# A change to a kernel

A Trainium2 kernel in raw Bass. Each change is traced through the code before it is run; then its result is given, and at the end why.

## The inputs

From the reference program:

~~~python
D_MODEL = 2048
BATCH = 1
SEQ = 256
DEPTH = 1
HEAD_DIM = 64
SWA_HEADS = 16
SWA_KV_HEADS = 2
SWA_WINDOW = 128
DSA_HEADS = 8
DSA_KV_RANK = 128
IDX_HEADS = 8
IDX_DIM = 64
DSA_TOPK_MAX = 256
QBLOCK = 128
RET_HEADS = 8
RET_CHUNK = 128
A_WIDTH = SWA_HEADS * HEAD_DIM
B_WIDTH = DSA_HEADS * HEAD_DIM
C_WIDTH = RET_HEADS * HEAD_DIM
MIX_WIDTH = A_WIDTH + B_WIDTH + C_WIDTH
MIX_COLS = (
    A_WIDTH, SWA_KV_HEADS * HEAD_DIM, SWA_KV_HEADS * HEAD_DIM,
    B_WIDTH, DSA_KV_RANK, IDX_HEADS * IDX_DIM, IDX_DIM, IDX_HEADS,
    C_WIDTH, C_WIDTH, C_WIDTH, C_WIDTH,
)
MIX_IN_WIDTH = sum(MIX_COLS)
MIX_SPLITS = [int(v) for v in np.cumsum(MIX_COLS)[:-1]]
D_FF = 5504
N_MOD = 9
EPS = 1e-6
kernel_name = "hymba_style_swa_dsa_retention_macaron"
_drawn_inputs = setup_inputs
def setup_inputs(seed: int = 0) -> dict:
    key = jax.random.key(seed)
    ks = jax.random.split(key, 17)
    f32 = jnp.float32
    nrm = lambda k, shp, sc: jax.random.normal(k, shp, f32) * sc
    return {
        "x": nrm(ks[0], (BATCH, SEQ, D_MODEL), 1.0),
        "c": nrm(ks[1], (BATCH, D_MODEL), 1.0),
        "ada_w": nrm(ks[2], (DEPTH, D_MODEL, N_MOD * D_MODEL), 0.5 * D_MODEL ** -0.5),
        "ada_b": nrm(ks[3], (DEPTH, N_MOD * D_MODEL), 0.01),
        "norm_g": 1.0 + nrm(ks[4], (DEPTH, 6, D_MODEL), 0.05),
        "ffn1_w_in": nrm(ks[5], (DEPTH, D_MODEL, 2 * D_FF), D_MODEL ** -0.5),
        "ffn1_w_out": nrm(ks[6], (DEPTH, D_FF, D_MODEL), D_FF ** -0.5),
        "ffn2_w_in": nrm(ks[7], (DEPTH, D_MODEL, 2 * D_FF), D_MODEL ** -0.5),
        "ffn2_w_out": nrm(ks[8], (DEPTH, D_FF, D_MODEL), D_FF ** -0.5),
        "mix_w_in": nrm(ks[9], (DEPTH, D_MODEL, MIX_IN_WIDTH), D_MODEL ** -0.5),
        "mix_w_out": nrm(ks[10], (DEPTH, MIX_WIDTH, D_MODEL), MIX_WIDTH ** -0.5),
        "swa_sinks": nrm(ks[11], (DEPTH, SWA_HEADS), 1.0),
        "dsa_kv_norm": 1.0 + nrm(ks[12], (DEPTH, DSA_KV_RANK), 0.05),
        "dsa_w_uk": nrm(ks[13], (DEPTH, DSA_KV_RANK, DSA_HEADS, HEAD_DIM), DSA_KV_RANK ** -0.5),
        "dsa_w_uv": nrm(ks[14], (DEPTH, DSA_KV_RANK, DSA_HEADS, HEAD_DIM), DSA_KV_RANK ** -0.5),
        "ret_norm": 1.0 + nrm(ks[15], (DEPTH, C_WIDTH), 0.05),
    }
def setup_inputs(seed=0):
    import zlib
    import numpy as np
    out = dict(_drawn_inputs(seed))
    spreads = {}
    factors = {}
    for name, (base, spread) in spreads.items():
        noise = np.random.default_rng([zlib.crc32(name.encode()), seed]).standard_normal(out[name].shape)
        drawn = base * np.exp(spread * noise) if base else spread * noise
        out[name] = __import__('jax').numpy.asarray(drawn.astype(out[name].dtype))
    for name, factor in factors.items():
        out[name] = (out[name] * factor).astype(out[name].dtype)
    return out
~~~

## The kernel

This version passes the check below. Parts that the changes do not touch are left out, as marked.

~~~python
from contextlib import ExitStack
import numpy as np
import concourse.bass as bass
from concourse import mybir
ALU = mybir.AluOpType
ACT = mybir.ActivationFunctionType
F32 = mybir.dt.float32
F32R = mybir.dt.float32r
AX_X = mybir.AxisListType.X
P = 128
SEQ, D, DFF = 256, 2048, 5504
TILES = SEQ // P
KD = D // P
NB = 512
HD = 64
A_HEADS, A_KV, B_HEADS, C_HEADS = 16, 2, 8, 8
KV_RANK = 128
# ... lines 18 to 24 left out
FBLOCKS = -(-DFF // NB)
# ... lines 26 to 35 left out
G_FFN = (0, FFN_GROUPS + PBLOCKS + 4)
G_IN = FFN_GROUPS
G_OUT = G_IN + PBLOCKS
Y_FFN = (0, 4 * FBLOCKS + 16)
Y_OUT = 4 * FBLOCKS
STRIP_CHUNKS = ((0, 4), (4, 4), (8, 4), (12, 4))
STRIPS = len(STRIP_CHUNKS)
OPENING = 5
KEPT = 3
BLOCK_COLS = (0, DFF, NB, DFF + NB, 2 * NB)
STRIP_UNITS = 2 * OPENING
STRIP_TILES = [2 * n for _, n in STRIP_CHUNKS]
# ... lines 48 to 50 left out
ADA_FFN1, ADA_FFN2 = 0, 6 * KD
UNIT_FFN1 = [11 * a // 5 for a in range(6 * KD)]
UNIT_FFN2 = [16 + 8 * a for a in range(KD)]
def first_count(s, i):
    return sum(STRIP_TILES[:s]) + i + 1
def block_of(s, i):
# ... lines 57 to 62 stand in the diff
    eng.wait_ge(sem, value)
def build(nc, x_in, c_in, ada_w, ada_b, norm_g, f1_in, f1_out, f2_in, f2_out, m_in, m_out, sinks_in,
          kvn_in, uk_in, uv_in, rn_in, consts, out):
    ctx = ExitStack()
    with ctx:
        def sb(name, shape, dt=F32):
            return ctx.enter_context(nc.sbuf_tensor(name, shape, dt))
        def sem(name):
            return ctx.enter_context(nc.semaphore(name))
        x_sb = sb("x_sb", [P, TILES, D])
        xT_hi = sb("xT_hi", [P, KD, SEQ], F32R)
        xT_lo = sb("xT_lo", [P, KD, SEQ], F32R)
        w_raw = sb("w_raw", [P, 4, 4, NB])
        w_hi = sb("w_hi", [P, 4, 2, NB], F32R)
        w_lo = sb("w_lo", [P, 4, 2, NB], F32R)
# ... lines 78 to 84 left out
        acc = arena[:, 0:4 * D].rearrange("p (m d) -> p m d", m=4)
# ... lines 86 to 91 left out
        first_slots = [ada_raw_slot(0), ada_raw_slot(1), acc[:, 0, :], acc[:, 3, :]]
        ident = sb("ident", [P, P])
        ones = sb("ones", [P, P])
# ... lines 95 to 98 left out
        spare = sb("spare", [P, 4 * SEQ])
        small_rows, more_rows, mod_rows = spare[0:7 * KD, 0:P], spare[0:2 * KD, P:2 * P], spare[0:KD, 2 * P:3 * P]
        cond = sb("cond", [P, KD])
# ... lines 102 to 130 left out
        pT = ta[:, 1536:2304].rearrange("p (b n) -> p b n", b=2)
        vpad = ta[:, 2304:2944].rearrange("p (t n) -> p t n", t=TILES)
        ckvT = ta[:, 3072:3328]
        ckv = ta[:, 3328:3584].rearrange("p (t n) -> p t n", t=TILES)
# ... lines 135 to 138 left out
        kpad = [spare[:, 0:SEQ], ta[:, 3584:3840], ty[:, 512:768], ty[:, 768:1024], ty[:, 2816:3072],
                spare[:, SEQ:2 * SEQ], spare[:, 2 * SEQ:3 * SEQ], spare[:, 3 * SEQ:4 * SEQ]]
        qlat_halves = (ty[:, 1024:2048], ty[:, 3072:4096])
        kdup = ty[:, 2048:2816].rearrange("p (t s n) -> p t s n", t=TILES, s=3)
        rw = ty[:, 2048:2816].rearrange("p (b n) -> p b n", b=2)
        o_raw = junk.rearrange("p (c n) -> p c n", n=SEQ)
        w_uv = work[:, 6144:6656]
        pick = work[:, 6656:7040]
        gpost = acc[:, 2, :]
# ... lines 148 to 162 stand in the diff
        ps_u = ctx.enter_context(nc.psum_tensor("ps_u", [P, 2, NB], F32))
        ps_t = ctx.enter_context(nc.psum_tensor("ps_t", [P, 2, NB], F32))
        ps_y = ctx.enter_context(nc.psum_tensor("ps_y", [P, 2, NB], F32))
        banks = [q[:, i, :] for q in (ps_g, ps_u, ps_t, ps_y) for i in range(2)]
        w_landed = [sem(f"w_landed{s}") for s in range(4)]
        ada_landed = [sem(f"ada_landed{s}") for s in range(4)]
        ada_later = [sem(f"ada_later{s}") for s in range(2)]
        cond_landed, c_landed, x_landed, const_landed = sem("cond_landed"), sem("c_landed"), sem("x_landed"), sem("const_landed")
        cond_raw, xn_first, partial_saved = sem("cond_raw"), sem("xn_first"), sem("partial_saved")
# ... lines 172 to 181 left out
        hi_done, lo_done, pe_used = sem("hi_done"), sem("lo_done"), sem("pe_used")
        ada_done = sem("ada_done")
        silu_done, h_done = sem("silu_done"), sem("h_done")
        ht_done, ht_hi_done, ht_lo_done = sem("ht_done"), sem("ht_hi_done"), sem("ht_lo_done")
        y_added, y_gated, proj_done = sem("y_added"), sem("y_gated"), sem("proj_done")
        cols_done, modcol_done = sem("cols_done"), sem("modcol_done")
# ... lines 188 to 198 left out
        pt_done, pt_copied, pv_done = sem("pt_done"), sem("pt_copied"), sem("pv_done")
# ... lines 200 to 211 left out
        LOGITS_AT, RET_AT, ROUND_AT = 21, 71, 35
# ... lines 213 to 219 left out
        def value_at(h):
            return head_at(h | 1 if h < A_HEADS else h) + 6
# ... lines 222 to 254 left out
        def xt_part(b, t):
            bank, col = (ps_t, ps_y)[t][:, b // 2, :], (b % 2) * 2 * P
# ... lines 257 to 265 left out
        def _(sp):
            def load_group(g, src_of):
                for s in range(4):
                    dst, src = src_of(s)
# ... lines 270 to 305 left out
            def first_tile(s, i):
                chunk, width = STRIP_CHUNKS[s][0] * P, STRIP_CHUNKS[s][1] * P
# ... lines 308 to 313 left out
            def first_weights(s, i):
                q, col, chunk = OPENING * s + i, BLOCK_COLS[block_of(s, i)], STRIP_CHUNKS[s][0]
# ... lines 316 to 319 left out
            for s in range(STRIPS):
                more = s + 1 < STRIPS
# ... lines 322 to 337 left out
            def load_parts(g, part):
                for s in range(4):
                    sp.wait_ge(lo_done, 8 * g - 8 + 2 * s + 2)
                    at = 0
# ... lines 342 to 369 left out
        def _(pool):
# ... lines 371 to 412 left out
            for t in range(TILES):
                for n in range(3):
                    nc.gpsimd.memset(vpad[:, t, 2 * n * HD:(2 * n + 1) * HD], 0.0).then_inc(pads_zero, 1)
# ... lines 416 to 425 left out
        def _(act):
# ... lines 427 to 430 left out
            for n in range(3):
                act.dma_start(small_rows[n * KD:(n + 1) * KD, :], norm_g[0, 2 * n].rearrange("(k p) -> k p", p=P)).then_inc(c_landed, 16)
            act.dma_start(small_rows[3 * KD:5 * KD, :], ada_b[0, 0:2 * D].rearrange("(k p) -> k p", p=P)).then_inc(c_landed, 16)
            act.dma_start(small_rows[5 * KD:7 * KD, :], ada_b[0, 3 * D:5 * D].rearrange("(k p) -> k p", p=P)).then_inc(c_landed, 16)
            act.dma_start(more_rows[:, :], ada_b[0, 6 * D:8 * D].rearrange("(k p) -> k p", p=P)).then_inc(c_landed, 16)
            act.wait_ge(cond_raw, 1)
            nc.scalar.activation(cond[:, :], ps_y[:, 1, 0:KD], ACT.Silu).then_inc(cond_ready, 1)
# ... lines 438 to 442 left out
            def hi_group(g, chunks, width, hooks=None, units=range(8)):
                for u in units:
                    s, hf = divmod(u, 2)
# ... lines 446 to 449 left out
                    nc.scalar.activation(w_hi[:, u % 4, 0:n, 0:width],
                                         w_raw[:, s, 2 * hf:2 * hf + n, 0:width],
                                         ACT.Copy).then_inc(hi_done, 3 if g in EARLY_GROUPS and u == 2 else 1)
                    for h in (hooks or {}).get(u, ()):
                        h()
            def early_high(g):
                def f():
                    act.wait_ge(w_landed[0], landed(g, 0))
                    act.wait_ge(pe_used, 8 * g - 8)
                    for u in range(2):
                        nc.scalar.activation(early_weights(g, u)[0], w_raw[:, 0, 2 * u:2 * u + 2, :], ACT.Copy).then_inc(early_hi, 1)
                return f
            def gate_high(n, pos, half):
                def f():
                    gate_free(act, n)
                    act.wait_ge(gate_scaled, n + 1)
                    cols = slice(half * D // 2, (half + 1) * D // 2)
                    nc.scalar.activation(gate_parts(n)[0][:, cols], acc[:, pos, cols], ACT.Copy).then_inc(gate_hi_done, 1)
                return f
            def silu_of(j, g, width):
                def f():
                    act.wait_ge(pe_used, 8 * g + 8)
                    need(act, h_done, j)
                    nc.scalar.activation(silu[:, :, 0:width], ps_g[:, :, 0:width], ACT.Silu).then_inc(silu_done, 1)
                return f
# ... lines 475 to 482 stand in the diff
                                         ACT.Copy).then_inc(ht_hi_done, 1)
                return f
            def ffn_act(f):
                g0, j0 = G_FFN[f], f * FBLOCKS
                if f == 1:
                    hi_group(g0 + 1, 4, NB, {2: [silu_of(j0, g0, NB)]})
                def hidden(j, g, width, third=None):
                    first, second = {}, {2: [silu_of(j0 + j, g, width)], 3: [ht_hi(j0 + j - 1, 4)]}
                    hi_group(g, 4, width, first)
                    hi_group(g + 1, 4, width, second)
# ... lines 493 to 513 left out
            def x_square(n, t, hf):
                act.wait_ge(x_new, 4 * (n - 1) + 2 * t + hf + 1)
                part = slice(hf * 1024, (hf + 1) * 1024)
                nc.scalar.activation(yacc[:, t, part], x_sb[:, t, part], ACT.Square, accum_out=ssx[:, t, hf:hf + 1]).then_inc(xsq_done, 1)
            def first_xt_hi(b):
                act.wait_ge(modcol_done, 1 + [chunk + n > 2 * b for chunk, n in STRIP_CHUNKS].index(True))
                for c in range(2):
                    k = 2 * b + c
                    ins = nc.scalar.activation(xT_raw[:, k, :], xT_raw[:, k, :], ACT.Identity, bias=modcol[:, 0, 1, k:k + 1],
                                               scale=modcol[:, 0, 0, k:k + 1])
                link(ins)
                nc.scalar.activation(xT_hi[:, 2 * b:2 * b + 2, :], xT_raw[:, 2 * b:2 * b + 2, :], ACT.Copy).then_inc(xt_hi_done, 1)
# ... lines 526 to 531 left out
            def xt_hi_part(n, b, t):
                if b == 0 and t == 0:
                    act.wait_ge(modcol_done, STRIPS + 2 * n)
                    act.wait_ge(ysq_done, SQ_PART * n)
                act.wait_ge(xt_done, 8 * n + 2 * t + b // 2 + 1)
                raw = raw_part(b, t)
                scaled(n, b, raw, xt_part(b, t), P)
                nc.scalar.activation(xT_hi[:, 2 * b:2 * b + 2, t * P:(t + 1) * P], raw.rearrange("p (c n) -> p c n", n=P),
                                     ACT.Copy).then_inc(xt_hi_done, 1)
            def xt_hi_pair(n, b):
# ... lines 542 to 544 left out
                nc.scalar.activation(xT_hi[:, 2 * b:2 * b + 2, :], raw_pair(b).rearrange("p (c n) -> p c n", n=SEQ),
                                     ACT.Copy).then_inc(xt_hi_done, 1)
# ... lines 547 to 580 left out
            nc.scalar.activation(gpre[:, :, :], ps_y[:, 0, 0:3 * KD].rearrange("p (n k) -> p n k", k=KD), ACT.Copy)
            nc.scalar.activation(bias1[:, :, :], ps_y[:, 0, 3 * KD:9 * KD].rearrange("p (n k) -> p n k", k=KD), ACT.Copy).then_inc(cond_ready, 1)
            act.wait_ge(rstd_ready, 1)
            for t in range(TILES):
                nc.scalar.activation(yacc[:, t, :], x_sb[:, t, :], ACT.Copy, scale=rstd[:, 2 + t:3 + t]).then_inc(xn_first, 1)
            for b in range(8):
                act.wait_ge(xt_done, b + 1 if b < 4 else 8)
                nc.scalar.activation(xT_raw[:, 2 * b:2 * b + 2, :], banks[b].rearrange("p (c n) -> p c n", n=SEQ), ACT.Copy).then_inc(xt_copied, 1)
            act.wait_ge(xt_copied, 8)
            def first_hi(v):
                q, hf = divmod(v, 2)
                if hf == 0:
                    act.wait_ge(w_landed[q % 4], 16 * (q // 4) + 16)
                need(act, pe_used, v - 3)
                nc.scalar.activation(w_hi[:, v % 4, :, :], w_raw[:, q % 4, 2 * hf:2 * hf + 2, :], ACT.Copy).then_inc(hi_done, 1)
# ... lines 596 to 601 stand in the diff
                first_hi(start + 1)
# ... lines 603 to 608 stand in the diff
                    save_partial(s, 0)
                    for i in range(6, STRIP_UNITS):
                        first_hi(start + i)
                    save_partial(s, 1)
            act.wait_ge(pe_used, 8 * OPENING - 8)
            nc.scalar.activation(silu[:, :, :], ps_g[:, :, :], ACT.Silu).then_inc(silu_done, 1)
            for i in range(6, 9):
                first_hi(8 * OPENING - STRIP_UNITS + i)
            act.wait_ge(h_done, 1)
            act.wait_ge(pe_used, 8 * OPENING - 4)
# ... lines 619 to 621 left out
            turn(0, Y_FFN[0] + 4 * FBLOCKS - 4, G_IN, NB)
            def proj_out(b):
                act.wait_ge(pe_used, 8 * (G_IN + b) + 8)
                ps = (ps_g, ps_u)[b % 2]
                if b == 0:
                    act.wait_ge(ada_done, ada_total(5))
# ... lines 628 to 642 left out
                if b == 7:
                    act.wait_ge(s_done, s_count("head", A_HEADS - 1))
                    nc.scalar.activation(cv, ps[:, :, :], ACT.Copy).then_inc(proj_done, 1)
                elif b == 8:
                    nc.scalar.activation(cgate, ps[:, :, :], ACT.Silu).then_inc(proj_done, 1)
                else:
                    nc.scalar.activation(stage[:, b % 2, :, 0:PWIDTH[b]], ps[:, :, 0:PWIDTH[b]], ACT.Copy).then_inc(proj_done, 1)
# ... lines 650 to 654 left out
            def misc_copy(kind, i):
# ... lines 656 to 659 left out
                if kind in ("k", "uk", "ck"):
                    if (kind, i) == ("uk", 0):
                        act.wait_ge(s_done, s_count("index", B_HEADS - 1))
                    if (kind, i) == ("ck", 0):
                        act.wait_ge(s_done, s_count("head", A_HEADS - 1))
                    first = 2 * i + (4 if kind == "uk" else 0)
                    nc.scalar.activation(kpad[first][key_half(0), :], src[key_half(0), :], ACT.Copy)
                    nc.scalar.activation(kpad[first + 1][key_half(1), :], src[key_half(1), :], ACT.Copy).then_inc(misc_copied, 1)
                    return
                if kind == "ckv":
                    dst = ckvT
                elif kind == "ql":
                    dst = qlatT(i)
                else:
                    dst = {"iq": iqT, "aq": qT_a, "bq": qT_b, "cq": cqT}[kind][:, i, :]
# ... lines 675 to 704 left out
            def split_hi(q):
# ... lines 706 to 708 left out
                dst = hT_hi[:, 2 * q:2 * q + 2, :] if q < 2 else xT_hi[:, 2 * q:2 * q + 2, :]
# ... lines 710 to 763 left out
        def _(dve):
# ... lines 765 to 769 left out
            def lo_group(g, chunks, width, hooks=None, units=range(8)):
                for u in units:
                    s, hf = divmod(u, 2)
                    n = min(2, chunks - 2 * hf)
                    dve.wait_ge(hi_done, 8 * g + u + 1)
                    nc.vector.tensor_tensor(w_lo[:, u % 4, 0:n, 0:width], w_raw[:, s, 2 * hf:2 * hf + n, 0:width],
                                            w_hi[:, u % 4, 0:n, 0:width].bitcast(F32),
                                            ALU.subtract).then_inc(lo_done, 3 if g in EARLY_GROUPS and u == 2 else 1)
# ... lines 778 to 781 left out
            def early_low(g):
                def f():
                    for u in range(2):
                        dve.wait_ge(early_hi, 2 * EARLY_GROUPS.index(g) + u + 1)
                        hi, lo = early_weights(g, u)
                        nc.vector.tensor_tensor(lo, w_raw[:, 0, 2 * u:2 * u + 2, :], hi.bitcast(F32), ALU.subtract).then_inc(early_lo, 1)
                return f
            def ada_unit(a):
                (mod, pos), k = MODS_LATER[a // KD], a % KD
                dve.wait_ge(ada_later[a % 2], 16 * (a // 2) + 16)
                dve.wait_ge(ada_done, ADA_PRE + a)
                if k == 0:
                    if mod == 3:
                        dve.wait_ge(cols_done, STRIPS)
# ... lines 796 to 806 left out
                ins.then_inc(ada_done, 1)
            def y_add(g, idx, n, fresh=False, pairs=(ps_y, ps_t)):
                def f():
                    dve.wait_ge(pe_used, 8 * g + 2 * n + 2)
                    need(dve, y_added, idx)
# ... lines 812 to 817 left out
            def h_mul(j, g, width, used=None, ps=ps_u):
                def f():
                    dve.wait_ge(silu_done, j + 1)
                    dve.wait_ge(pe_used, 8 * g + 8 if used is None else used)
                    need(dve, ht_done, j)
                    nc.vector.tensor_tensor(hbuf[:, :, 0:width], ps[:, :, 0:width], silu[:, :, 0:width],
                                            ALU.mult).then_inc(h_done, 1)
                return f
# ... lines 826 to 833 stand in the diff
                                            hi[:, 0:chunks, :].bitcast(F32), ALU.subtract).then_inc(ht_lo_done, 1)
                return f
            def turn_hidden(j, rows):
                def f():
                    if rows == 0:
# ... lines 839 to 845 stand in the diff
                return f
            def column_sums(i, half):
                def f():
                    n, scale = 1 + i // 2, i % 2
                    dve.wait_ge(turned_done, 2 * i + half + 1)
                    sums = modcol[:, n, 1 - scale, half * KD // 2:(half + 1) * KD // 2]
                    ins = nc.vector.reduce_sum(sums, ps_y[:, :, :].rearrange("p b (c n) -> p (b c) n", n=P), AX_X)
# ... lines 853 to 856 left out
                    ins = nc.vector.tensor_tensor(modcol[:, n, 1 - scale, :], modcol[:, n, 1 - scale, :], bias1[:, 2 + i, :], ALU.add)
                    if scale:
# ... lines 859 to 862 left out
            def gate_gain(n, pos, weight):
                def f():
                    dve.wait_ge(gpost_landed, 16 * n + 16)
                    dve.wait_ge(ada_done, ada_total((2, 5, 8)[n]))
                    nc.vector.scalar_tensor_tensor(acc[:, pos, :], acc[:, pos, :], weight, gpost, ALU.mult, ALU.mult).then_inc(gate_scaled, 1)
                return f
            def gate_low(n, pos, half):
                def f():
                    dve.wait_ge(gate_hi_done, 2 * n + half + 1)
                    hi, lo = gate_parts(n)
                    cols = slice(half * D // 2, (half + 1) * D // 2)
                    nc.vector.tensor_tensor(lo[:, cols], acc[:, pos, cols], hi[:, cols].bitcast(F32), ALU.subtract).then_inc(gate_lo_done, 1)
                return f
            def ffn_dve(f):
                g0, j0, y0 = G_FFN[f], f * FBLOCKS, Y_FFN[f]
                if f == 1:
                    lo_group(g0 + 1, 4, NB)
                def hidden(j, g, width):
                    parts = [{}, {}, {}]
                    if f == 0 and j in ROWS_AT:
                        parts[0][6] = [column_sums(ROWS_AT.index(j), 0)]
# ... lines 884 to 890 stand in the diff
                    if j == FBLOCKS - 1:
                        parts[0].setdefault(4, []).append(gate_gain(2 * f, 1 if f == 0 else 3, 0.5))
                    if j == FBLOCKS - 1:
                        for half in range(2):
                            parts[2].setdefault(5 + 2 * half, []).append(gate_low(2 * f, 1 if f == 0 else 3, half))
                    parts[2].setdefault(2, []).append(h_mul(j0 + j, g + 1, width))
# ... lines 897 to 901 left out
                if f == 1:
                    lo_group(g0 + 2, 4, NB, {2: [h_mul(j0, g0 + 1, NB)], **{4 + rows: [turn_hidden(j0, rows)] for rows in range(P // BLOCK)}})
                    lo_group(g0 + 3, 4, NB, {4: [ht_lo(j0, 4)]})
                    lo_group(g0 + 4, 4, NB, {2: [h_mul(j0 + 1, g0 + 3, NB)], 4: [y_add(g0 + 4, y0, 0, True)], 6: [y_add(g0 + 4, y0 + 1, 1, True)]})
                else:
                    lo_group(g0 + 5, 4, NB, {1: [h_mul(1, 0, NB, 8 * OPENING - 2, ps_y), ht_lo(0, 4)],
# ... lines 908 to 912 left out
                last = FBLOCKS - 1
# ... lines 914 to 921 left out
            def turn(n, rows, g, y0, gn, width, pairs=(ps_y, ps_t)):
# ... lines 923 to 935 left out
                def last_add(b, t):
# ... lines 937 to 939 left out
                    else:
                        dve.wait_ge(pe_used, 8 * g + 2 * b + 2)
# ... lines 942 to 944 left out
                def variance(col, parts):
                    link(nc.vector.reduce_sum(ss[:, col:col + 1], parts, AX_X))
                    nc.vector.tensor_scalar(ss[:, col:col + 1], ss[:, col:col + 1], 1.0 / D, EPS, ALU.mult, ALU.add).then_inc(var_ready, 1)
# ... lines 948 to 960 left out
                def xt_rest(b, t=None):
                    dve.wait_ge(xt_hi_done, xt_count(p, b, t))
                    if t is None:
                        lo, hi, raw = xT_lo[:, 2 * b:2 * b + 2, :], xT_hi[:, 2 * b:2 * b + 2, :], raw_pair(b).rearrange("p (c n) -> p c n", n=SEQ)
                    else:
                        rows = slice(t * P, (t + 1) * P)
                        lo, hi, raw = xT_lo[:, 2 * b:2 * b + 2, rows], xT_hi[:, 2 * b:2 * b + 2, rows], raw_part(b, t).rearrange("p (c n) -> p c n", n=P)
# ... lines 968 to 1018 left out
            sums_at = {}
            def first_ada(s, i):
                width = STRIP_CHUNKS[s][1] * P
                depth = D // 2 // width
                dve.wait_ge(ada_landed[i % 4], 32 * ((first_count(s, i) - 1) // 4) + 32)
                for k in range(depth):
                    part = (even, odd)[k % 2][:, s % 2, :, 0:width]
                    raw = first_slots[i % 4].rearrange("p (m k n) -> p m k n", m=2, k=depth)[:, :, k, :]
                    weight = cond[:, depth * i + k:depth * i + k + 1]
                    if i == 0 and k < 2:
                        ins = nc.vector.tensor_scalar(part, raw, weight, None, ALU.mult)
                    else:
                        dve.wait_ge(*sums_at[k % 2])
                        ins = nc.vector.scalar_tensor_tensor(part, raw, weight, part, ALU.mult, ALU.add)
                    if k == depth - 1:
                        ins.then_inc(ada_done, 1)
                        sums_at[k % 2] = (ada_done, first_count(s, i))
                    else:
                        ins.then_inc(dve_chain, 1)
                        chain[0] += 1
                        sums_at[k % 2] = (dve_chain, chain[0])
            def first_lo(v):
                q, hf = divmod(v, 2)
                dve.wait_ge(hi_done, v + 1)
                nc.vector.tensor_tensor(w_lo[:, v % 4, :, :], w_raw[:, q % 4, 2 * hf:2 * hf + 2, :], w_hi[:, v % 4, :, :].bitcast(F32),
                                        ALU.subtract).then_inc(lo_done, 1)
            def first_columns(s):
                dve.wait_ge(cols_done, s + 1)
# ... lines 1047 to 1052 left out
            def first_xt_lo(b):
                dve.wait_ge(xt_hi_done, b + 1)
                nc.vector.tensor_tensor(xT_lo[:, 2 * b:2 * b + 2, :], xT_raw[:, 2 * b:2 * b + 2, :],
                                        xT_hi[:, 2 * b:2 * b + 2, :].bitcast(F32), ALU.subtract).then_inc(xt_lo_done, 1)
            dve.wait_ge(cond_ready, 1)
            first_ada(0, 0)
            first_ada(0, 1)
# ... lines 1060 to 1062 left out
            for i in range(2, STRIP_TILES[0]):
                first_ada(0, i)
            dve.wait_ge(cond_ready, 2)
            for s in range(STRIPS):
                start, more = STRIP_UNITS * s, s + 1 < STRIPS
                first_lo(start)
# ... lines 1069 to 1075 stand in the diff
                if more:
                    first_ada(s + 1, 1)
                first_lo(start + 3)
                first_lo(start + 4)
                if not more:
# ... lines 1081 to 1085 left out
                    continue
                first_ada(s + 1, 2)
                first_lo(start + 5)
                first_lo(start + 6)
                first_ada(s + 1, 3)
# ... lines 1091 to 1098 left out
            def key_columns():
                dve.wait_ge(proj_done, 2)
                for n_, a in enumerate((0, HD, 3 * P)):
                    for dup in range(2):
                        last = nc.vector.tensor_copy(kdup[:, :, n_, dup * HD:(dup + 1) * HD], stage[:, 1, :, a:a + HD])
                last.then_inc(kdup_done, 1)
# ... lines 1105 to 1110 left out
            def latents():
                dve.wait_ge(rstd_ready, norms[0])
                for t in range(TILES):
                    last = nc.vector.scalar_tensor_tensor(ckv[:, t, :], stage[:, 0, t, 0:KV_RANK], rstd[:, 4 + t:5 + t],
                                                          kvg[:, :], ALU.mult, ALU.mult)
                last.then_inc(ckv_ready, 1)
            def index_mask():
                nc.vector.tensor_scalar(pick, dist_b[:, :], 0.1 * BIG, -1e37, ALU.is_ge, ALU.mult)
            def index_score(h):
                dve.wait_ge(s_done, s_count("index", h))
                ps, part = ps_t[:, h % 2, :], rw[:, h % 2, :]
# ... lines 1122 to 1124 left out
                nc.vector.tensor_scalar(part[:, P:3 * P], ps[:, P:3 * P], 0.0, iws[:, 1, h:h + 1], ALU.max, ALU.mult).then_inc(s_used, 1)
                dve.wait_ge(s_used, s_count("index", h))
                link(nc.vector.tensor_tensor(pick, pick, part, ALU.add))
            def top_round():
                for t in range(TILES):
                    keys = slice(0, P) if t == 0 else slice(P, 3 * P)
                    last = nc.vector.max(top8[:, t, :], pick[:, keys])
                link(last)
                for t in range(TILES):
                    keys = slice(0, P) if t == 0 else slice(P, 3 * P)
                    last = nc.vector.match_replace(pick[:, keys], top8[:, t, :], pick[:, keys], -3e38)
# ... lines 1136 to 1160 left out
            def split_lo(q):
                dve.wait_ge(o_hi_done, q + 1)
                hi, lo = (hT_hi, hT_lo) if q < 2 else (xT_hi, xT_lo)
# ... lines 1164 to 1258 left out
        def _(pe):
            def half_unit(a_hi, a_lo, chunk0, b, n, width, o, t, first, last_unit):
                rows = slice(t * P, (t + 1) * P)
# ... lines 1262 to 1268 left out
            def high_first_half(n, g, b, t, width, o):
                rows = slice(t * P, (t + 1) * P)
                hi, lo = early_weights(g, b) if b < 2 else (w_hi[:, b, :, :], w_lo[:, b, :, :])
# ... lines 1272 to 1311 left out
            def transpose_h(j, chunks, y_before, ps=ps_t):
                pe.wait_ge(h_done, j + 1)
                need(pe, y_added, y_before)
                for c in range(chunks):
                    for t in range(TILES):
                        col = (c % 2) * SEQ + t * P
# ... lines 1318 to 1333 left out
            def gate_rows(n, pairs=(ps_g, ps_u)):
                hi, lo = gate_parts(n)
# ... lines 1336 to 1342 left out
            def warm(n, ps):
                for _ in range(n):
                    nc.tensor.matmul(ps[:, 0, 0:P], ident[:, :], ident[:, :], start=True, stop=True)
# ... lines 1346 to 1362 left out
            def first_group(n, g, width, ps, ps_warm):
# ... lines 1364 to 1368 left out
                for t in range(TILES):
                    for b in range(4):
# ... lines 1371 to 1378 left out
                        if t == 1:
                            ins.then_inc(pe_used, 1)
                            x_pair(n, 4 + b)
                for b in range(4, 8):
                    pe.wait_ge(lo_done, 8 * g + b + 1)
                    pe.wait_ge(xt_lo_done, xt_count(n, b))
                    unit(xT_hi, xT_lo, 2 * b, b % 4, 2, width, lambda t: ps[:, t, 0:width], False, b == 7).then_inc(pe_used, 1)
            def ffn_pe(f):
                g0, j0, y0 = G_FFN[f], f * FBLOCKS, Y_FFN[f]
                if f == 1:
                    in_group(g0 + 1, NB, ps_u)
                def hidden(j, g, width):
                    need(pe, silu_done, j0 + j)
                    hooks = {}
# ... lines 1393 to 1399 stand in the diff
                    pe.wait_ge(ht_lo_done, j0 + j)
                    if f == 0 and j in ROWS_AT:
                        pe.wait_ge(sums_ready, 2 * ROWS_AT.index(j) + 2)
                    out_group(g + 2, hT_hi, hT_lo, 0, 4, y0 + 4 * (j - 1), range(0, 2))
                    if j == FBLOCKS - 1:
                        pe.wait_ge(silu_done, j0 + j + 1)
                        transpose_h(j0 + j, TAIL // P, 0, ps_g)
                    out_group(g + 2, hT_hi, hT_lo, 0, 4, y0 + 4 * (j - 1), range(2, 4))
                if f == 0:
                    def second_transpose():
                        transpose_h(1, 4, y0 + 4)
                    pe.wait_ge(ht_lo_done, 1)
# ... lines 1412 to 1414 left out
                    pe.wait_ge(ht_lo_done, 2)
# ... lines 1416 to 1420 left out
                last = FBLOCKS - 1
                hidden(last, g0 + 5 + 3 * LOOP, TAIL)
                pe.wait_ge(ht_lo_done, j0 + FBLOCKS)
# ... lines 1424 to 1429 left out
            nc.tensor.transpose(ps_y[:, 1, 0:KD], mod_rows[:, :], ident[0:KD, 0:KD]).then_inc(cond_raw, 1)
            pe.wait_ge(c_landed, 16 * 6)
            nc.tensor.transpose(ps_y[:, 0, 0:7 * KD], small_rows[:, :], ident[0:7 * KD, 0:7 * KD])
            nc.tensor.transpose(ps_y[:, 0, 7 * KD:9 * KD], more_rows[:, :], ident[0:2 * KD, 0:2 * KD]).then_inc(small_done, 1)
            warm(50, ps_g)
            pe.wait_ge(cond_ready, 2)
            for t in range(TILES):
                pe.wait_ge(xn_first, t + 1)
                for k in range(KD):
                    ins = nc.tensor.transpose(banks[k // 2][:, (k % 2) * SEQ + t * P:(k % 2) * SEQ + (t + 1) * P],
                                              yacc[:, t, k * P:(k + 1) * P], ident[:, :])
                    if t == 1 and k % 2:
                        ins.then_inc(xt_done, 1)
            pe.wait_ge(consts_set, 1)
# ... lines 1444 to 1469 stand in the diff
                    for c in range(2):
                        k, rows = 2 * pair + c, slice(t * P, (t + 1) * P)
                        nc.tensor.matmul(ps[:, t, :], xT_hi[:, k, rows], w_hi[:, v % 4, c, :], start=k == 0, stop=False)
                        nc.tensor.matmul(ps[:, t, :], xT_hi[:, k, rows], w_lo[:, v % 4, c, :], start=False, stop=False)
                pe.wait_ge(xt_lo_done, pair + 1)
                for t in range(TILES):
                    for c in range(2):
                        k, rows = 2 * pair + c, slice(t * P, (t + 1) * P)
                        ins = nc.tensor.matmul(ps[:, t, :], xT_lo[:, k, rows], w_hi[:, v % 4, c, :], start=False, stop=stop and c == 1)
                ins.then_inc(pe_used, 1)
            def take_partial(e, ps):
# ... lines 1481 to 1499 stand in the diff
                            pe.wait_ge(silu_done, 2)
                            transpose_h(0, 4, 0)
                        else:
# ... lines 1503 to 1515 stand in the diff
                    pe.wait_ge(xt_lo_done, pair + 1)
                    unit(xT_hi, xT_lo, 2 * pair, v % 4, 2, NB, lambda t: ps[:, t, :], v // STRIP_UNITS == 0 and hf == 0,
                         pair == KD // 2 - 1 if b < KEPT else hf == 1).then_inc(pe_used, 1)
            ffn_pe(0)
            first_group(1, G_IN, NB, ps_g, ps_g)
# ... lines 1521 to 1523 left out
            def scores_free(count):
                need(pe, s_used, min(count - 2, B_HEADS + HEADS))
                need(pe, r_decayed, count - 2 - B_HEADS - HEADS)
            def pair_scores(pair):
                for bank, first, second in pair:
                    nc.tensor.matmul(bank[:, 0:first[1].shape[1]], first[0], first[1], start=True, stop=True)
                for bank, first, second in pair:
                    nc.tensor.matmul(bank[:, first[1].shape[1]:3 * P], second[0], second[1], start=True, stop=True).then_inc(s_done, 1)
            def index_logits(q):
# ... lines 1533 to 1536 left out
                pair = []
                for i in range(2):
                    rows, keys = key_half(i), kpad[4 + i]
                    pair.append((ps_t[:, i, :], (iqT[rows, q, 0:P], keys[rows, 0:P]), (iqT[rows, q, P:SEQ], keys[rows, :])))
                pair_scores(pair)
            def key_scores(q):
                scores_free(s_count("head", 2 * q + 1))
                pe.wait_ge(misc_copied, misc_count("aq", q))
                pair = []
                for i in range(2):
                    rows, keys = key_half(i), kpad[2 * (2 * q // (A_HEADS // A_KV)) + i]
                    pair.append((ps_t[:, i, :], (qT_a[rows, q, 0:P], keys[rows, 0:P]), (qT_a[rows, q, P:SEQ], keys[rows, :])))
                pair_scores(pair)
            def head_scores(h):
                scores_free(s_count("head", h))
                bank = ps_t[:, (s_count("head", h) - 1) % 2, :]
                pe.wait_ge(misc_copied, misc_count("ql", h - A_HEADS))
                ins = two_tiles(bank, lambda t: qlatT(h - A_HEADS)[:, t * P:(t + 1) * P], ckvT)
                ins.then_inc(s_done, 1)
            def head_transposes(h):
                need(pe, pt_copied, h)
                pe.wait_ge(p_ready, h + 1)
                for c in range(3):
                    ins = nc.tensor.transpose(ps_y[:, 0, c * P:(c + 1) * P], pr[:, h % 2, c * P:(c + 1) * P], ident[:, :])
                ins.then_inc(pt_done, 1)
            def values_bank(u):
                miscs, pairs, latents = copies_before(u)
# ... lines 1564 to 1578 stand in the diff
                if h == 0:
                    pe.wait_ge(tab_landed, 16 * 2)
                nc.tensor.matmul(ps_y[:, 1, SEQ:2 * SEQ], w_uv[:, h // 2 * P:(h // 2 + 1) * P], olatT,
                                 start=True, stop=True).then_inc(uv_done, 1)
            def misc(kind, i, at):
                out = ps_y[:, 1, SEQ:2 * SEQ]
                values_bank(at)
# ... lines 1586 to 1591 left out
                else:
# ... lines 1593 to 1596 left out
                    block, col = {"iq": (0 if i < 3 else 1, P + i * P if i < 3 else 2 * P), "aq": (2 + i // 4, (i % 4) * P), "bq": (4, i * P),
# ... lines 1598 to 1608 left out
            def retention_scores(q):
                scores_free(s_count("ret", 2 * q + 1))
                pair = []
                for i in range(2):
                    rows, keys = key_half(i), kpad[2 * q + i]
# ... lines 1614 to 1616 left out
            def retention_values(h):
                pe.wait_ge(r_decayed, h + 1)
                if h == 0:
                    pe.wait_ge(proj_done, 8)
                    pe.wait_ge(pt_copied, HEADS)
                if h == 4:
                    pe.wait_ge(o_copied, A_HEADS // 2 + B_HEADS)
                v = [cv[:, t, h * HD:(h + 1) * HD] for t in range(TILES)]
                bank, col = ps_y[:, h // 4, :], (h % 4) * HD
# ... lines 1626 to 1637 left out
            def mix_unit(u):
                g, v = G_IN + u // 8, u % 8
                pe.wait_ge(lo_done, 8 * g + v + 1)
                if u < OUT0:
# ... lines 1642 to 1645 left out
                    unit(xT_hi, xT_lo, 2 * v, v % 4, 2, width, lambda t: ps[:, t, 0:width], v == 0, v == 7).then_inc(pe_used, 1)
                else:
                    y, pair = (u - OUT0) // 2, 2 * ((u - OUT0) // 8) + v % 2
# ... lines 1649 to 1654 left out
                    pe.wait_ge(o_lo_done, pair + 1)
                    a_hi, a_lo = (hT_hi, hT_lo) if u < OUT0 + 8 else (xT_hi, xT_lo)
                    unit(a_hi, a_lo, 2 * pair, v % 4, 2, NB, lambda t: ps[:, t, :], v % 2 == 0, v % 2 == 1).then_inc(pe_used, 1)
            for u in range(8, MIX_UNITS - 4):
                mix_unit(u)
                for h in range(B_HEADS):
# ... lines 1661 to 1675 stand in the diff
                        head_scores(h)
                    if u == head_at(h) and h < A_HEADS and h % 2 == 0:
                        key_scores(h // 2)
                if 0 <= u - RET_AT - 2 < C_HEADS:
                    retention_values(u - RET_AT - 2)
# ... lines 1681 to 1684 left out
                if u == OUT0 + 24:
                    pe.wait_ge(ro_copied, 2)
                    pe.wait_ge(o_lo_done, 8)
                    gate_rows(1, (ps_t, ps_y))
            last_blocks(G_OUT + 3, xT_hi, xT_lo, 12, 4, Y_OUT + 12, (ps_u, ps_g))
# ... lines 1690 to 1718 left out
~~~

## The check

Each version is built for the chip and then run in the instruction-level simulator with its race detector on. The run must end, and the outputs must be finite and agree with the reference within bounds. A version can fail by a data race, a semaphore race, a deadlock, NaN or inf, wrong values, a read of memory that it has not written, or a refusal by the build. The simulator fills memory that was never written with NaN and refuses most reads of bytes that still belong to an earlier tile.

## Change 1, to the kernel above

~~~diff
--- before.py
+++ after.py
@@ -57,6 +57,9 @@
     return (3, 0, 4, 1, 2)[i] if s < STRIPS - 1 else i
 def ada_total(mod):
     return ADA_PRE + KD * ([m for m, _ in MODS_LATER].index(mod) + 1)
+def on_vector(j):
+    f, i = divmod(j, FBLOCKS)
+    return i < FBLOCKS - 1 and (f == 1 or i in (1, 3, 5, 7))
 def need(eng, sem, value):
     if isinstance(value, int) and value <= 0:
         return
@@ -148,15 +151,15 @@
         even = acc[:, 1, :].rearrange("p (s m n) -> p s m n", s=2, m=2)
         odd = junk.rearrange("p (s m n) -> p s m n", s=2, m=2)
         partial = acc[:, 2, :].rearrange("p (e t n) -> p e t n", e=2, t=TILES)
-        h_turned = acc[:, 1, 0:4 * SEQ].rearrange("p (c n) -> p c n", n=SEQ)
+        h_turned = [part.rearrange("p (c n) -> p c n", n=SEQ) for part in (spare[:, :], acc[:, 1, 0:4 * SEQ])]
         BLOCK = 32
         def key_half(i):
             return slice((i % 2) * HD, (i % 2 + 1) * HD)
         def w_ukT(h):
             return kpad[4 + 2 * (h // 4) + h % 2][:, (h // 2 % 2) * P:(h // 2 % 2 + 1) * P]
         def values_of(t, h):
-            at = 2 * (h // (A_HEADS // A_KV)) * HD + (0 if h % 2 else HD)
-            return vpad[:, t, at:at + P]
+            at = (2 * (h // (A_HEADS // A_KV)) + 1) * HD
+            return vpad[:, t, at:at + HD]
         def qlatT(h):
             return qlat_halves[h // 4][:, (h % 4) * SEQ:(h % 4 + 1) * SEQ]
         ps_g = ctx.enter_context(nc.psum_tensor("ps_g", [P, 2, NB], F32))
@@ -475,8 +478,8 @@
             def ht_hi(j, chunks, dst=hT_hi, ps=ps_t):
                 def f():
                     act.wait_ge(ht_done, j + 1)
-                    if FBLOCKS <= j < 2 * FBLOCKS - 1:
-                        nc.scalar.activation(dst[:, :, :], h_turned, ACT.Copy).then_inc(ht_hi_done, 1)
+                    if on_vector(j):
+                        nc.scalar.activation(dst[:, :, :], h_turned[j // FBLOCKS], ACT.Copy).then_inc(ht_hi_done, 1)
                         return
                     nc.scalar.activation(dst[:, 0:chunks, :],
                                          ps[:, :, :].rearrange("p b (c n) -> p (b c) n", n=SEQ)[:, 0:chunks, :],
@@ -596,6 +599,14 @@
             def save_partial(s, e):
                 act.wait_ge(pe_used, STRIP_UNITS * s + 4 * e + 2)
                 nc.scalar.activation(partial[:, e, :, :], ps_y[:, :, :], ACT.Copy).then_inc(partial_saved, 1)
+            def first_products(s):
+                act.wait_ge(ada_landed[0], 32 * ((first_count(s, 0) - 1) // 4) + 32)
+                act.wait_ge(ada_done, first_count(s, 0) - 1)
+                need(act, cols_done, s - 1)
+                raw = first_slots[0].rearrange("p (m k n) -> p m k n", m=2, k=2)
+                for k in range(2):
+                    ins = nc.scalar.activation((even, odd)[k][:, s % 2, :, :], raw[:, :, k, :], ACT.Copy, scale=cond[:, k:k + 1])
+                ins.then_inc(ada_done, 1)
             for s in range(STRIPS):
                 start = STRIP_UNITS * s
                 first_hi(start)
@@ -603,6 +614,8 @@
                 first_xt_hi(2 * s)
                 first_hi(start + 2)
                 first_xt_hi(2 * s + 1)
+                if s + 1 < STRIPS:
+                    first_products(s + 1)
                 for i in range(3, 6):
                     first_hi(start + i)
                 if s < STRIPS - 1:
@@ -826,8 +839,8 @@
             def ht_lo(j, chunks, hi=hT_hi, lo=hT_lo, ps=ps_t):
                 def f():
                     dve.wait_ge(ht_hi_done, j + 1)
-                    if FBLOCKS <= j < 2 * FBLOCKS - 1:
-                        nc.vector.tensor_tensor(lo[:, :, :], h_turned, hi[:, :, :].bitcast(F32), ALU.subtract).then_inc(ht_lo_done, 1)
+                    if on_vector(j):
+                        nc.vector.tensor_tensor(lo[:, :, :], h_turned[j // FBLOCKS], hi[:, :, :].bitcast(F32), ALU.subtract).then_inc(ht_lo_done, 1)
                         return
                     nc.vector.tensor_tensor(lo[:, 0:chunks, :],
                                             ps[:, :, :].rearrange("p b (c n) -> p (b c) n", n=SEQ)[:, 0:chunks, :],
@@ -839,7 +852,7 @@
                         dve.wait_ge(h_done, j + 1)
                     src = hbuf[rows * BLOCK:(rows + 1) * BLOCK, :, :].rearrange("p t (c n) -> p t c n", n=P)
                     for q in range(P // BLOCK):
-                        dst = h_turned[q * BLOCK:(q + 1) * BLOCK, :, :].rearrange("p c (t n) -> p t c n", n=P)
+                        dst = h_turned[j // FBLOCKS][q * BLOCK:(q + 1) * BLOCK, :, :].rearrange("p c (t n) -> p t c n", n=P)
                         ins = nc.vector.transpose(dst[:, :, :, rows * BLOCK:(rows + 1) * BLOCK], src[:, :, :, q * BLOCK:(q + 1) * BLOCK])
                     if rows == P // BLOCK - 1:
                         ins.then_inc(ht_done, 1)
@@ -884,7 +897,7 @@
                         parts[1][3] = [column_sums(ROWS_AT.index(j), 1)]
                     parts[0].setdefault(0, []).append(y_add(g - 1, y0 + 4 * (j - 2) + 2, 2, j == 2))
                     parts[0].setdefault(2, []).append(y_add(g - 1, y0 + 4 * (j - 2) + 3, 3, j == 2))
-                    if f == 1:
+                    if on_vector(j0 + j - 1):
                         for rows in range(P // BLOCK):
                             parts[0].setdefault(3 + rows, []).append(turn_hidden(j0 + j - 1, rows))
                     parts[1].setdefault(4, []).append(ht_lo(j0 + j - 1, 4))
@@ -1069,7 +1082,7 @@
                 first_lo(start + 1)
                 first_columns(s)
                 if more:
-                    first_ada(s + 1, 0)
+                    sums_at[0] = sums_at[1] = (ada_done, first_count(s + 1, 0))
                 first_xt_lo(2 * s)
                 first_lo(start + 2)
                 first_xt_lo(2 * s + 1)
@@ -1393,7 +1406,7 @@
                     if f == 0 and j in ROWS_AT:
                         hooks = {1: [turned_half(ROWS_AT.index(j), 0)], 7: [turned_half(ROWS_AT.index(j), 1)]}
                     in_group(g, width, ps_g, hooks)
-                    if f == 0:
+                    if not on_vector(j0 + j - 1):
                         transpose_h(j0 + j - 1, 4, y0 + 4 * (j - 1))
                     need(pe, h_done, j0 + j)
                     in_group(g + 1, width, ps_u)
@@ -1444,26 +1457,17 @@
             pe.wait_ge(xt_copied, 1)
             warm(8, ps_g)
             pe.wait_ge(xt_copied, 8)
-            def column_sum(s, i):
-                (m, c), part = divmod(i // 2, 4), (even, odd)[i % 2]
-                k = STRIP_CHUNKS[s][0] + c
-                return nc.tensor.matmul(ps_y[:, 0, m * KD + k:m * KD + k + 1], part[:, s % 2, m, c * P:(c + 1) * P], ones[:, 0:1],
-                                        start=i % 2 == 0, stop=i % 2 == 1)
-            def sums_free(s):
+            def first_sums(s):
+                chunk, chunks = STRIP_CHUNKS[s]
                 pe.wait_ge(ada_done, first_count(s, STRIP_TILES[s] - 1))
                 need(pe, modcol_done, s)
-            def unit_with_sums(s, pair, v, ps):
-                done = 0
-                for t in range(TILES):
-                    for c in range(2):
-                        k, rows = 2 * pair + c, slice(t * P, (t + 1) * P)
-                        for n, (x, w) in enumerate(((xT_hi, w_hi), (xT_hi, w_lo), (xT_lo, w_hi))):
-                            ins = nc.tensor.matmul(ps[:, t, :], x[:, k, rows], w[:, v % 4, c, :], start=k == 0 and n == 0, stop=False)
-                            for _ in range(2 if n == 2 else 1):
-                                col = column_sum(s, done)
-                                done += 1
-                ins.then_inc(pe_used, 1)
-                col.then_inc(cols_done, 1)
+                for m in range(2):
+                    for c in range(chunks):
+                        k = chunk + c
+                        col = ps_y[:, 0, m * KD + k:m * KD + k + 1]
+                        nc.tensor.matmul(col, even[:, s % 2, m, c * P:(c + 1) * P], ones[:, 0:1], start=True, stop=False)
+                        ins = nc.tensor.matmul(col, odd[:, s % 2, m, c * P:(c + 1) * P], ones[:, 0:1], start=False, stop=True)
+                ins.then_inc(cols_done, 1)
             def high_first_unit(pair, v, ps, stop):
                 pe.wait_ge(xt_hi_done, pair + 1)
                 for t in range(TILES):
@@ -1481,19 +1485,18 @@
                 for t in range(TILES):
                     nc.tensor.matmul(ps[:, t, :], ident[:, :], partial[:, e, t, :], start=True, stop=False)
             warm(12, ps_g)
-            sums_free(0)
-            for i in range(16):
-                ins = column_sum(0, i)
-            ins.then_inc(cols_done, 1)
+            first_sums(0)
             for s in range(STRIPS):
                 last = s == STRIPS - 1
                 if s:
                     pe.wait_ge(modcol_done, s + 1)
+                if s and not last:
+                    take_partial(0, ps_y)
                 for i in range(STRIP_UNITS):
                     v, (q, hf) = STRIP_UNITS * s + i, divmod(i, 2)
                     b, pair = block_of(s, q), 2 * s + hf
                     ps = (ps_g, ps_u, ps_t, ps_y, ps_g if last else ps_y)[b]
-                    if b == KEPT and hf == 0 and s:
+                    if last and b == KEPT and hf == 0:
                         take_partial(0, ps_y)
                     if b == KEPT + 1 and hf == 0:
                         if last:
@@ -1503,13 +1506,11 @@
                             pe.wait_ge(partial_saved, 2 * s + 1)
                         if s:
                             take_partial(1, ps)
+                    if i == STRIP_UNITS - 1 and not last:
+                        pe.wait_ge(partial_saved, 2 * s + 2)
+                        warm(6, ps_y)
+                        first_sums(s + 1)
                     pe.wait_ge(lo_done, v + 1)
-                    if i == STRIP_UNITS - 2 and not last:
-                        pe.wait_ge(partial_saved, 2 * s + 2)
-                        warm(16, ps_y)
-                        sums_free(s + 1)
-                        unit_with_sums(s + 1, pair, v, ps)
-                        continue
                     if q == 0:
                         high_first_unit(pair, v, ps, hf == 1 if b == KEPT else pair == KD // 2 - 1)
                         continue
@@ -1564,15 +1565,21 @@
                 need(pe, misc_copied, miscs)
                 need(pe, o_copied, pairs)
                 need(pe, ol_copied, latents)
+            def pair_values(q):
+                pe.wait_ge(pt_copied, 2 * q + 2)
+                values_bank(value_at(2 * q))
+                o = [ps_y[key_half(i), 1, 0:SEQ] for i in range(2)]
+                for i in range(2):
+                    nc.tensor.matmul(o[i], values_of(0, 2 * q + i), pT[:, i, 0:SEQ], start=True, stop=False)
+                for i in range(2):
+                    nc.tensor.matmul(o[i][:, P:SEQ], values_of(1, 2 * q + i), pT[:, i, SEQ:3 * P],
+                                     start=False, stop=True).then_inc(pv_done, 1)
             def head_values(h):
                 pe.wait_ge(pt_copied, h + 1)
                 values_bank(value_at(h))
                 o = ps_y[:, 1, 0:SEQ]
-                values = [values_of(t, h) if h < A_HEADS else ckv[:, t, :] for t in range(TILES)]
-                second, more = h < A_HEADS and h % 2 == 1, h < A_HEADS and h % 2 == 0
-                nc.tensor.matmul(o, values[0], pT[:, h % 2, 0:SEQ], start=not second, stop=False)
-                ins = nc.tensor.matmul(o[:, P:SEQ], values[1], pT[:, h % 2, SEQ:3 * P], start=False, stop=not more)
-                ins.then_inc(pv_done, 1)
+                nc.tensor.matmul(o, ckv[:, 0, :], pT[:, h % 2, 0:SEQ], start=True, stop=False)
+                nc.tensor.matmul(o[:, P:SEQ], ckv[:, 1, :], pT[:, h % 2, SEQ:3 * P], start=False, stop=True).then_inc(pv_done, 1)
             def latent_values(h):
                 pe.wait_ge(ol_copied, h + 1)
                 values_bank(up_at(h))
@@ -1661,15 +1668,17 @@
                     if u == up_at(h):
                         latent_values(h)
                 for h in range(HEADS):
-                    if u == value_at(h):
+                    if u == value_at(h) and h >= A_HEADS:
                         head_values(h)
+                    if u == value_at(h) and h < A_HEADS and h % 2 == 0:
+                        pair_values(h // 2)
                 for h in range(HEADS):
                     if u == head_at(h) + 4:
                         head_transposes(h)
                 for kind, i, at in MISC:
                     if u == at:
                         misc(kind, i, at)
-                if 0 <= u - LOGITS_AT < B_HEADS and (u - LOGITS_AT) % 2 == 0:
+                if 0 <= u - LOGITS_AT < B_HEADS and (u - LOGITS_AT) % 2 == 1:
                     index_logits((u - LOGITS_AT) // 2)
                 for h in range(HEADS):
                     if u == head_at(h) and h >= A_HEADS:
~~~

### Trace

1. The hunks, in order.
- `on_vector(j)`: new; true for i in (1, 3, 5, 7) of FFN 0 and for i < 10 of FFN 1.
- `h_turned`: becomes a list; entry 0 is `spare`, entry 1 is `acc[:, 1, 0:1024]`. `values_of` narrows to HD columns.
- `ht_hi`, `ht_lo`, `turn_hidden`: source and destination are chosen by `on_vector` and `j // FBLOCKS`.
- `first_products(s)`: ScalarE takes over `first_ada(s, 0)`, touching `first_slots[0]`, `even`, `odd` and `ada_done`.
- DVE `hidden`: calls `turn_hidden` when `on_vector(j0 + j - 1)`. `sums_at` is set by hand.
- PE `hidden`: `transpose_h` runs only when not `on_vector`.
- `first_sums` replaces the interleaved column sums. `take_partial(0)` moves to the strip's start for middle strips.
- `pair_values` replaces two `head_values` calls. `index_logits` moves by one unit.

2. `first_products(1)`: `first_count(1, 0)` = 8 + 0 + 1 = 9. It waits `ada_landed[0]` >= 32*(8//4)+32 = 96 and `ada_done` >= 8. Its depth is 1024/512 = 2, matching `k=2` in its view. The last of its two activations raises `ada_done` to 9. DVE's `first_ada(1, 1)` waits on `sums_at[k]` = (ada_done, 9) before accumulating. Could the ScalarE and VectorE increments meet each other's waits? ScalarE waits for 8, which needs all eight DVE increments, and DVE's next increment follows the wait for 9, so the order is fixed.

3. Reuse of `even[:, s % 2]`: `first_products(2)` writes half 0, last read by `first_sums(0)`. `need(act, cols_done, 1)` covers that. `first_products(3)` writes half 1 and needs `cols_done` >= 2, which comes from `first_sums(1)` at the end of PE strip 0. ScalarE reaches that call in strip 2, so no cycle appears.

4. `first_sums(s + 1)` at i = 9: the last unit is q = 4, block 2, in `ps_t`, while the sums go to `ps_y` bank 0. The PE waits `partial_saved` >= 2*s + 2, so both saved partials have left `ps_y`. The early `take_partial(0, ps_y)` comes after `pe.wait_ge(modcol_done, s + 1)`, so DVE has finished with the sums. For middle strips q = 0 is block 3, and `start=k == 0` is false at pair 2s > 0. The seed written by the PE therefore accumulates, and its columns carry written bits.

5. `pair_values(q)`: the outputs are partitions 0:64 and 64:128 of `ps_y` bank 1. Does the second `start=True` clear the first group? The Trainium skill's PSUM page says the zero region is the bank times the quadrants written. Quadrants 0-1 and 2-3 are disjoint, so it does not. `pt_copied` >= 2q+2 covers both `pT` slots, and `pv_done` still gains two per pair. The two engines' vpad columns at (2*kv+1)*64 are where even heads found their values before (offset 64 into the slice starting at 2*kv*64), so the data column agrees. The copy engine's waits on `pv_done` are left out.

6. `index_logits`: offsets 1, 3, 5, 7 give q = 0, 1, 2, 3 at u = 22, 24, 26, 28. All four still run. The neighbouring score order depends on left-out `head_at`.

7. Hidden transposes, first trips. FBLOCKS = ceil(5504/512) = 11. The opening handles `BLOCK_COLS = (0, DFF, NB, DFF + NB, 2 * NB)`: gate 0, up 0, gate 1, up 1, gate 2. That is 40 units, or groups 0 to 4. DVE then runs an explicit `lo_group(g0 + 5, ...)` with `h_mul(1, 0, NB, 8 * OPENING - 2, ps_y)`. Which `hidden(j, g)` comes first in FFN 0? `hidden(2, ...)` would load gate 2 again, and its `y_add(g - 1, y0 + 2, 2, True)` at g = 5 would wait on group 4, an opening group rather than an output group. `hidden(last, g0 + 5 + 3 * LOOP)` fits 29 for j = 10, and stepping back by 3 gives g = 8 for j = 3, leaving groups 5, 6, 7 for up 2, out 0 and out 1. FFN 0 therefore starts at `hidden(3)`.

8. Who turns block 1 of FFN 0? `on_vector(1)` is true. `turn_hidden(1, rows)` would be queued only by `hidden(2)`, which FFN 0 does not run. The PE side still has `def second_transpose(): transpose_h(1, 4, y0 + 4)` with no `on_vector` test, and the printed `pe.wait_ge(ht_lo_done, 2)` expects block 1's halves. That transpose fills `ps_t` and raises `ht_done` to 2. ScalarE's `ht_hi(1, ...)` passes its wait for 2, then takes the new branch and copies `h_turned[0]`, which is `spare`, instead of `ps_t`. The calls for j = 1 are in left-out lines, but both functions branch on j whatever else is passed.

9. What does `spare` hold then? `small_rows` wrote rows 0:112 of columns 0:128, `more_rows` rows 0:32 of 128:256, and `mod_rows` rows 0:16 of 256:384. The other printed users are `kpad[0]` and `kpad[5:8]`, filled in the mixer after FFN 0. No printed line writes columns 384:1024. The activation over `dst[:, :, :]` reads all 1024 columns, so it reads bytes never written, which hold NaN. Even written bytes would be norm gains, not hidden values.

10. Later trips: `hidden(4)` turns block 3 on DVE into `spare` and PE skips it. `hidden(3)` leaves block 2 to PE, and block 9 is turned by PE in `hidden(10)`. `h_mul` with `need(dve, ht_done, j)` keeps the mixed PE and DVE increments in order. FFN 1 starts with `turn_hidden(j0, rows)` and j = 12 falls in `hidden(2)`, so it is complete.

11. Weighing: the strip and pair changes close on their waits. Block 1 of FFN 0 has its consumer moved to `spare` while its producer stays on PE. That happens on every schedule, with no wait left unmet, so no hang precedes it. The forecast is a read of unwritten `spare` in `ht_hi(1)`; seen by its symptom, it would be NaN spreading through `hT_hi` into the output.

Verdict before the run: it reads memory that it has not written, or goes out of bounds (chance of passing: 6 in 100).

### Result

The version read memory that it had not written, or went out of bounds.

~~~text
RuntimeError: Attempt to read data for sbuf tensor spare (id: 22) accessed memory that's partially uninitialized
~~~

## Trying a fix

Step 8 found this, with step 9. The partially uninitialized `spare` is `h_turned[0]`: `on_vector(1)` sends block 1's `ht_hi` there, while `second_transpose` fills `ps_t`. Dropping 1 from the tuple returns both readers to `ps_t`; no printed opening line turns it on VectorE.

~~~diff
--- before.py
+++ after.py
@@ -60,5 +60,5 @@
 def on_vector(j):
     f, i = divmod(j, FBLOCKS)
-    return i < FBLOCKS - 1 and (f == 1 or i in (1, 3, 5, 7))
+    return i < FBLOCKS - 1 and (f == 1 or i in (3, 5, 7))
 def need(eng, sem, value):
     if isinstance(value, int) and value <= 0:
~~~

Blocks 0, 1 and 2 of FFN 0 are now both produced and read in `ps_t`; blocks 3, 5 and 7 are turned into all of `spare` by hidden trips 4, 6 and 8 before `ht_done` rises. `h_mul` waits on `ht_done`, so the mixed increments stay ordered. The remaining risk is a second fault the read hid, in later trips or in `pair_values`, whose copy waits are left out. Passing is likely. Chance of passing: 87 in 100.

The patched version passed the check.

The run confirms that with block 1 read from `ps_t` nothing unwritten is read and the outputs agree; the patched version was not run on a chip. The patch cures the fault. It gives up a VectorE turn for block 1 that the change never supplied, and keeps blocks 3, 5 and 7. No hunk was run alone, so `pair_values` is not proven by itself, and no other printed place needs mending.

## Why change 1 failed

The deciding rule comes from the code: the writer and the readers of a block must choose the same buffer. `act.wait_ge(ht_done, j + 1)` counts transposes and does not say where they landed, so PE's increment for block 1 lets ScalarE go on to a buffer in which nobody put block 1. Before the change the readers' test `FBLOCKS <= j < 2 * FBLOCKS - 1` was false for every block of FFN 0, and both sides used PSUM there. A chip would take bytes that are not block 1's hidden values, so by the code its output would be wrong too (not run).

The trace in hindsight. The forecast of an unwritten read was right; the symptom in step 11, NaN spreading into the output, was not, because the simulator stopped at the read itself. Step 8 decided it, with step 7's start at `hidden(3)`, which rested on a count around left-out loops.

Step 5 is false in "where even heads found their values before (offset 64 into the slice starting at 2*kv*64)": the slice starting there was the odd heads'; even heads' slice started at (2*kv+1)*64, values at offset 0. The new column still agrees.

Step 9 is false in "No printed line writes columns 384:1024": `turn_hidden(3, ...)` and the `kpad` copies do, but later than this read. It is also false in "Even written bytes would be norm gains": only rows 0:48 of `small_rows` are `norm_g`; its other rows and `more_rows` hold `ada_b`.

Steps 5, 6 and 8 met left-out lines. The failing result and the pass after a one-value repair together settle that block 1's readers were diverted. The patched version keeps the strip, pair and `index_logits` changes, which settles those doubts for the check.

To carry over. When a predicate moves a per-block transpose to another engine and buffer, check every block it selects, the peeled opening and closing ones included, for a producer call that uses the same predicate. A wait satisfied by the old producer can hide the mismatch.
